# A change to a kernel

A Trainium2 kernel in raw Bass for eight cores. Each change is traced through the code before it is run; then its result is given, and at the end why.

## The reference

~~~python
import jax, jax.numpy as jnp
from jax import lax
import numpy as np
D_MODEL = 1024
BATCH = 4
SEQ = 4096
DEPTH = 1
CHUNK = 64
Q_BLOCK = 128
HEAD_DIM = 64
ROPE_THETA = 10000.0
EPS = 1e-6
N_DIFF_HEADS = 4
DIFF_V_DIM = 2 * HEAD_DIM
DIFF_QK = N_DIFF_HEADS * 2 * HEAD_DIM
DIFF_V = N_DIFF_HEADS * DIFF_V_DIM
N_FOX_HEADS = 8
FOX_W = N_FOX_HEADS * HEAD_DIM
MIX_W = DIFF_V + FOX_W
PROJ_WIDTHS = (DIFF_QK, DIFF_QK, DIFF_V, FOX_W, FOX_W, FOX_W, N_FOX_HEADS)
D_IN = sum(PROJ_WIDTHS)
N_GROUPS = 4
EXPERTS_PER_GROUP = 4
N_EXPERTS = N_GROUPS * EXPERTS_PER_GROUP
TOP_K_IN_GROUP = 2
D_EXPERT = D_MODEL // 2
def _rmsnorm(x, g):
    xf = x.astype(jnp.float32)
    y = xf * lax.rsqrt(jnp.mean(xf * xf, axis=-1, keepdims=True) + EPS)
    return (y * g.astype(jnp.float32)).astype(x.dtype)
def _rotate_half(x):
    x1, x2 = jnp.split(x, 2, axis=-1)
    return jnp.concatenate([-x2, x1], axis=-1)
def _rope(x, cos, sin):
    return (x * cos + _rotate_half(x) * sin).astype(x.dtype)
def _diff_attention(q1, q2, k1, k2, v, lam):
    S = q1.shape[2]
    scale = HEAD_DIM ** -0.5
    outs = []
    for blk in range(S // Q_BLOCK):
        q0, q1_end = blk * Q_BLOCK, (blk + 1) * Q_BLOCK
        t = np.arange(q0, q1_end)
        s = np.arange(q1_end)
        mask = (s[None, :] // CHUNK) <= (t[:, None] // CHUNK)
        def probs(q, k):
            logits = jnp.einsum('bhqd,bhkd->bhqk', q[:, :, q0:q1_end], k[:, :, :q1_end]).astype(jnp.float32) * scale
            return jax.nn.softmax(jnp.where(mask, logits, -jnp.inf), axis=-1)
        w = probs(q1, k1) - lam * probs(q2, k2)
        outs.append(jnp.einsum('bhqk,bhkd->bhqd', w.astype(v.dtype), v[:, :, :q1_end]))
    return jnp.concatenate(outs, axis=2)
def _forgetting_attention(q, k, v, cum_logf):
    S = q.shape[2]
    scale = HEAD_DIM ** -0.5
    outs = []
    for blk in range(S // Q_BLOCK):
        q0, q_end = blk * Q_BLOCK, (blk + 1) * Q_BLOCK
        t = np.arange(q0, q_end)
        s = np.arange(q_end)
        mask = s[None, :] <= t[:, None]
        logits = jnp.einsum('bhqd,bhkd->bhqk', q[:, :, q0:q_end], k[:, :, :q_end]).astype(jnp.float32) * scale
        logits = logits + cum_logf[:, :, q0:q_end, None] - cum_logf[:, :, None, :q_end]
        p = jax.nn.softmax(jnp.where(mask, logits, -jnp.inf), axis=-1)
        outs.append(jnp.einsum('bhqk,bhkd->bhqd', p.astype(v.dtype), v[:, :, :q_end]))
    return jnp.concatenate(outs, axis=2)
def _hier_moe(h, wg_r, bg_r, we_r, be_r, w_gate, w_up, w_down):
    g_logits = (h @ wg_r).astype(jnp.float32) + bg_r.astype(jnp.float32)
    g_probs = jax.nn.softmax(g_logits, axis=-1)
    g_w, g_idx = lax.top_k(g_probs, 1)
    e_logits = (h @ we_r).astype(jnp.float32) + be_r.astype(jnp.float32)
    e_logits = e_logits.reshape(-1, N_GROUPS, EXPERTS_PER_GROUP)
    sel = jnp.take_along_axis(e_logits, g_idx[:, :, None], axis=1)[:, 0]
    top_v, top_i = lax.top_k(sel, TOP_K_IN_GROUP)
    weights = g_w * jax.nn.softmax(top_v, axis=-1)
    expert_ids = g_idx * EXPERTS_PER_GROUP + top_i
    combine = jnp.sum(jax.nn.one_hot(expert_ids, N_EXPERTS, dtype=jnp.float32) * weights[:, :, None], axis=1)
    y = jnp.zeros_like(h)
    for e in range(N_EXPERTS):
        a = jax.nn.silu(h @ w_gate[e]) * (h @ w_up[e])
        y = y + combine[:, e:e + 1].astype(h.dtype) * (a @ w_down[e])
    return y
def setup_inputs(seed: int = 0) -> dict:
    key = jax.random.key(seed)
    ks = jax.random.split(key, 20)
    f32 = jnp.float32
    nrm = lambda k, shape, s: jax.random.normal(k, shape, f32) * s
    gain = lambda k, shape: 1.0 + 0.02 * jax.random.normal(k, shape, f32)
    return {
        "x": jax.random.normal(ks[0], (BATCH, SEQ, D_MODEL), f32),
        "norm_attn_g": gain(ks[1], (DEPTH, D_MODEL)),
        "w_in": nrm(ks[2], (DEPTH, D_MODEL, D_IN), D_MODEL ** -0.5),
        "b_forget": jax.random.uniform(ks[3], (DEPTH, N_FOX_HEADS), f32, 1.0, 4.0),
        "lambda_q1": nrm(ks[4], (DEPTH, HEAD_DIM), 0.1),
        "lambda_k1": nrm(ks[5], (DEPTH, HEAD_DIM), 0.1),
        "lambda_q2": nrm(ks[6], (DEPTH, HEAD_DIM), 0.1),
        "lambda_k2": nrm(ks[7], (DEPTH, HEAD_DIM), 0.1),
        "diff_norm_g": gain(ks[8], (DEPTH, DIFF_V_DIM)),
        "w_out": nrm(ks[9], (DEPTH, MIX_W, D_MODEL), MIX_W ** -0.5),
        "norm_ffn_g": gain(ks[10], (DEPTH, D_MODEL)),
        "router_group_w": nrm(ks[11], (DEPTH, D_MODEL, N_GROUPS), D_MODEL ** -0.5),
        "router_group_b": nrm(ks[12], (DEPTH, N_GROUPS), 0.01),
        "router_expert_w": nrm(ks[13], (DEPTH, D_MODEL, N_EXPERTS), D_MODEL ** -0.5),
        "router_expert_b": nrm(ks[14], (DEPTH, N_EXPERTS), 0.01),
        "w_gate": nrm(ks[15], (DEPTH, N_EXPERTS, D_MODEL, D_EXPERT), D_MODEL ** -0.5),
        "w_up": nrm(ks[16], (DEPTH, N_EXPERTS, D_MODEL, D_EXPERT), D_MODEL ** -0.5),
        "w_down": nrm(ks[17], (DEPTH, N_EXPERTS, D_EXPERT, D_MODEL), D_EXPERT ** -0.5),
        "norm_final_g": gain(ks[18], (D_MODEL,)),
    }
def reference(x, norm_attn_g, w_in, b_forget, lambda_q1, lambda_k1, lambda_q2, lambda_k2,
              diff_norm_g, w_out, norm_ffn_g, router_group_w, router_group_b,
              router_expert_w, router_expert_b, w_gate, w_up, w_down, norm_final_g):
    B, S, D = x.shape
    pos = jnp.arange(S, dtype=jnp.float32)
    inv_freq = 1.0 / (ROPE_THETA ** (jnp.arange(0, HEAD_DIM, 2, dtype=jnp.float32) / HEAD_DIM))
    ang = pos[:, None] * inv_freq[None, :]
    ang = jnp.concatenate([ang, ang], axis=-1)
    cos, sin = jnp.cos(ang), jnp.sin(ang)
    splits = [int(i) for i in np.cumsum(PROJ_WIDTHS)[:-1]]
    for l in range(DEPTH):
        lam_init = 0.8 - 0.6 * float(np.exp(-0.3 * l))
        h = _rmsnorm(x, norm_attn_g[l])
        proj = h @ w_in[l]
        q_d, k_d, v_d, q_f, k_f, v_f, f_logit = jnp.split(proj, splits, axis=-1)
        q_d = _rope(q_d.reshape(B, S, N_DIFF_HEADS, 2, HEAD_DIM).transpose(3, 0, 2, 1, 4), cos, sin)
        k_d = _rope(k_d.reshape(B, S, N_DIFF_HEADS, 2, HEAD_DIM).transpose(3, 0, 2, 1, 4), cos, sin)
        v_d = v_d.reshape(B, S, N_DIFF_HEADS, DIFF_V_DIM).transpose(0, 2, 1, 3)
        lam = (jnp.exp(jnp.sum(lambda_q1[l].astype(jnp.float32) * lambda_k1[l].astype(jnp.float32)))
               - jnp.exp(jnp.sum(lambda_q2[l].astype(jnp.float32) * lambda_k2[l].astype(jnp.float32)))
               + lam_init)
        o_d = _diff_attention(q_d[0], q_d[1], k_d[0], k_d[1], v_d, lam)
        o_d = _rmsnorm(o_d, diff_norm_g[l]) * (1.0 - lam_init)
        o_d = o_d.transpose(0, 2, 1, 3).reshape(B, S, DIFF_V).astype(x.dtype)
        to_heads = lambda t: t.reshape(B, S, N_FOX_HEADS, HEAD_DIM).transpose(0, 2, 1, 3)
        log_f = jax.nn.log_sigmoid(f_logit.astype(jnp.float32) + b_forget[l].astype(jnp.float32))
        cum_logf = jnp.cumsum(log_f.transpose(0, 2, 1), axis=-1)
        o_f = _forgetting_attention(to_heads(q_f), to_heads(k_f), to_heads(v_f), cum_logf)
        o_f = o_f.transpose(0, 2, 1, 3).reshape(B, S, FOX_W).astype(x.dtype)
        x = x + jnp.concatenate([o_d, o_f], axis=-1) @ w_out[l]
        hm = _rmsnorm(x, norm_ffn_g[l]).reshape(B * S, D)
        y = _hier_moe(hm, router_group_w[l], router_group_b[l], router_expert_w[l], router_expert_b[l],
                      w_gate[l], w_up[l], w_down[l])
        x = x + y.reshape(B, S, D)
    return _rmsnorm(x, norm_final_g)
~~~

## The kernel

This version passes the check below. Parts that the changes do not touch are left out, as marked.

~~~python
import numpy as np
import ml_dtypes
from contextlib import ExitStack
import concourse.bass as bass
import concourse.mybir as mybir
from concourse.bass_utils import run_bass_kernel_spmd
F32 = mybir.dt.float32
BF16 = mybir.dt.bfloat16
I32 = mybir.dt.int32
AF = mybir.ActivationFunctionType
ALU = mybir.AluOpType
AX = mybir.AxisListType
EPS = 1e-6
LAM_INIT = 0.8 - 0.6 * 1.0
NEXP = 16
CAP = 512
NSLOT = NEXP * CAP
# ... lines 18 to 21 left out
RING = 6
# ... lines 23 to 31 left out
    return js
def own_tile(tk):
    return 8 * (tk // 4) + tk % 4
def key_steps(i):
    m, second = i // 2, i % 2
# ... lines 37 to 44 stand in the diff
        ks = key_steps(i)
        for s, (kb, under) in enumerate(ks):
            masks += 1 if under else 0
            steps.append({"u": u, "d": d, "i": i, "s": s, "kb": kb, "mask": masks if under else 0,
                          "first": s == 0, "last": s == len(ks) - 1})
    last = {st["u"]: g for g, st in enumerate(steps) if st["last"]}
    return units, steps, last
def build():
    nc = bass.Bass("TRN2", target_bir_lowering=False)
    def din(name, shape, dt=F32):
        return nc.dram_tensor(name, list(shape), dt, kind="ExternalInput").ap()
    xb = din("xb", [4096, 1024])
    w_in = din("w_in", [1024, 3080])
    wkp_d = din("wkp", [1024, 512])
    wqp_d = din("wqp", [1024, 512])
    cos_d = din("cosp", [128, 4096])
# ... lines 61 to 67 stand in the diff
    tri_d = din("tri", [128, 128])
    onesf_d = din("onesf", [128, 128])
    g_attn = din("g_attn", [1, 1024])
    g_ffn = din("g_ffn", [1, 1024])
    g_fin = din("g_fin", [1, 1024])
    bfor = din("bfor", [1, 8])
    lam_d = din("lamv", [1, 256])
    dng = din("dng", [1, 128])
    w_out = din("w_out", [1024, 1024])
    rw_d = din("rw", [1024, 20])
    rb_d = din("rb", [1, 20])
    wg_d = din("wg", [16, 1024, 512])
    wu_d = din("wu", [16, 1024, 512])
    wd_d = din("wd", [16, 512, 1024])
    ebase_d = din("ebase", [128, 256])
    ustrict_d = din("ustrict", [128, 128], BF16)
    onesb_d = din("onesb", [128, 128], BF16)
    xs_d = nc.dram_tensor("xs_scratch", [NSLOT, 1024], BF16).ap()
# ... lines 86 to 89 left out
    ys_d = nc.dram_tensor("ys_scratch", [NSLOT, 1024], F32).ap()
    out = nc.dram_tensor("out", [2048, 1024], F32, kind="ExternalOutput").ap()
    with ExitStack() as es:
        uniq = [0]
        def sb(sc, name, shape, dt):
            uniq[0] += 1
            return sc.enter_context(nc.sbuf_tensor("s%d_%s" % (uniq[0], name), list(shape), dt))
        def sem(sc, name):
            uniq[0] += 1
            return sc.enter_context(nc.semaphore("m%d_%s" % (uniq[0], name)))
# ... lines 100 to 110 left out
        Otok = sb(es, "Otok", [128, 16, 1024], BF16)
        wo = nc.alloc_sbuf_tensor_at("wo_top", [128, 8, 1024], BF16, offset=SBUF_TOP - 16384)
        wo_in = sem(es, "wo_in")
        def mm_group(e, out_ap, pairs):
            n = len(pairs)
            for k, (l, r) in enumerate(pairs):
                last = e.matmul(out=out_ap, lhsT=l, rhs=r, start=(k == 0), stop=(k == n - 1))
            return last
        def w_cols(ap):
            return ap.rearrange("(c p) n -> p c n", p=128)
        def turn_weights(e, lo, hi):
            for k in range(lo, hi):
                ex = k // 3
                dst, w = ((wgb_d, wg_d), (wub_d, wu_d), (wdb_d, wd_d))[k % 3]
                e.dma_start(out=dst[ex].rearrange("(p a) n -> p (a n)", p=128),
# ... lines 126 to 133 stand in the diff
            for g in range(NS):
                e.wait_ge(s["scored"], g + 1)
# ... lines 136 to 150 stand in the diff
                for z in range(2):
                    kb = st["kb"] + k
                    mm = e.matmul(out=banks[2 * (g % 2) + z][:, k * 256:(k + 1) * 256],
# ... lines 154 to 161 stand in the diff
                e.wait_ge(s["powered"], g + 1)
        with ExitStack() as pf:
            KT = sb(pf, "KT", [128, 4, 4096], BF16)
            QT = sb(pf, "QT", [128, 4, 2048], BF16)
            V = sb(pf, "V", [128, 32, 4, 130], BF16)
# ... lines 167 to 169 left out
            with ExitStack() as ph:
                hT = sb(ph, "hT", [128, 8, 4096], BF16)
                with ExitStack() as sw:
                    xt = [Otok[:, 2 * i:2 * i + 2, :].rearrange("p a b -> p (a b)").bitcast(F32) for i in range(3)]
                    gb = Otok[:, 6:8, :].rearrange("p a b -> p (a b)").bitcast(F32)
                    wV = Otok[:, 8:12, :].rearrange("p a b -> p (a b)").rearrange("p (c n) -> p c n", c=8)
                    wQ = Otok[:, 12:16, :].rearrange("p a b -> p (a b)").rearrange("p (c n) -> p c n", c=8)
                    wK = sb(sw, "wK", [128, 8, 512], BF16)
                    wF = sb(sw, "wF", [128, 8, 8], BF16)
                    hb = [sb(sw, "hb%d" % i, [128, 1024], BF16) for i in range(2)]
                    ss = sb(sw, "ss", [128, 32], F32)
                    ct = sb(sw, "ct", [128, 512], F32)
                    sn = sb(sw, "sn", [128, 512], F32)
                    tAc, tAs, tBc, tBs = [eb[:, 2 * i:2 * i + 2, :, :].rearrange("p a b c -> p (a b c)") for i in range(4)]
                    rot = [[sb(sw, "rot%d%d" % (i, h), [128, 512], BF16) for h in range(2)] for i in range(2)]
                    x_in = [sem(sw, "x_in%d" % i) for i in range(3)]
                    squared = sem(sw, "squared")
                    rooted = sem(sw, "rooted")
                    rs_ok = sem(sw, "rs_ok")
                    hb_ok = sem(sw, "hb_ok")
                    turned = sem(sw, "turned")
                    hT_ok = sem(sw, "hT_ok")
                    idb_in = sem(sw, "idb_in")
                    gb_in = sem(sw, "gb_in")
                    bf_in = sem(sw, "bf_in")
                    wK_in = sem(sw, "wK_in")
                    wV_in = sem(sw, "wV_in")
                    wQ_in = sem(sw, "wQ_in")
                    wF_in = sem(sw, "wF_in")
                    trig_in = sem(sw, "trig_in")
                    half_done = sem(sw, "half_done")
                    half_used = sem(sw, "half_used")
                    roped = sem(sw, "roped")
                    moved = [sem(sw, "moved%d" % i) for i in range(2)]
# ... lines 204 to 210 stand in the diff
                        if blk % 2 == 0:
                            jobs += [(blk, "Q", p) for p in range(2)]
                    job_no = {j: k for k, j in enumerate(jobs)}
                    NJOB = len(jobs)
                    last_job = {blk: max(k for k, j in enumerate(jobs) if j[0] == blk) for blk in range(8)}
                    with nc.Block() as block:
                        @block.sync
                        def _(e):
                            def fetch(n):
# ... lines 220 to 227 stand in the diff
                                e.dma_start(out=ct[:], in_=cos_d[:, blk * 512:(blk + 1) * 512]).then_inc(trig_in, 16)
                                e.dma_start(out=sn[:], in_=sin_d[:, blk * 512:(blk + 1) * 512]).then_inc(trig_in, 16)
                            e.dma_start(out=identb[:], in_=identb_d).then_inc(idb_in, 16)
                            fetch(0)
                            e.dma_start(out=gb, in_=g_attn.broadcast_to([128, 1024])).then_inc(gb_in, 16)
# ... lines 233 to 235 left out
                            trig(0)
                            for n in range(3, 7):
                                fetch(n)
                            for blk in range(8):
                                for n in range(4 * blk + 7, min(4 * blk + 11, 32)):
# ... lines 241 to 247 stand in the diff
                                e.wait_ge(x_in[n % 3], 16 * (n // 3 + 1))
                                if n >= 2:
                                    e.wait_ge(turned, n - 1)
                                e.activation(out=hb[n % 2][:], in_=xt[n % 3], func=AF.Square,
                                             accum_out=ss[:, n:n + 1]).then_inc(squared, 1)
# ... lines 253 to 255 left out
                            def relocate(k):
                                blk, kind, p = jobs[k]
                                e.wait_ge(roped, 2 * k + 2)
                                for h in range(2):
                                    for z in range(2):
                                        for half in range(2):
                                            at = 64 * z + 32 * half
                                            dst = (KT[at:at + 32, 2 * p + h, blk * 512:(blk + 1) * 512] if kind == "K"
                                                   else QT[at:at + 32, 2 * p + h, (blk // 2) * 512:(blk // 2 + 1) * 512])
# ... lines 265 to 349 left out
                        def _(e):
                            def turn(n):
# ... lines 352 to 355 left out
                                for c in range(8):
                                    last = e.transpose(out=pTv[:, c * 128:(c + 1) * 128], in_=hb[n % 2][:, c * 128:(c + 1) * 128],
                                                       identity=identb[:])
                                last.then_inc(turned, 1)
# ... lines 360 to 395 left out
                wKf = sb(ph, "wKf", [128, 8, 512], BF16)
                wVf = Otok[:, 8:16, 512:1024]
                wQf = Otok[:, 0:8, 512:1024]
                wf_in = [sem(ph, "wf_in%d" % i) for i in range(3)]
                with ExitStack() as at:
# ... lines 401 to 407 stand in the diff
                    le = sb(at, "le", [128, 2], F32)
                    neglam = sb(at, "neglam", [128, 1], F32)
# ... lines 410 to 424 stand in the diff
                            e.dma_start(out=maskd, in_=maskd_d).then_inc(s["mask_in"], 16)
                            e.dma_start(out=lamt, in_=lam_d.broadcast_to([128, 256])).then_inc(lam_in, 16)
                            e.dma_start(out=gsc[:], in_=dng.broadcast_to([128, 128])).then_inc(gsc_in, 16)
                        @block.gpsimd
                        def _(e):
# ... lines 430 to 434 left out
                        def _(e):
                            e.wait_ge(s["dve_step"], 2)
                            e.activation(out=le[:], in_=ls[:], func=AF.Exp).then_inc(lam_exp, 1)
                            attn_act(e, s, PT)
                        @block.vector
                        def _(e):
                            done = [0]
                            def step(ins):
# ... lines 443 to 451 stand in the diff
                                e.tensor_scalar(out=A1[0], in0=b1[:, 0:128], scalar1=rr[:, 0:1], scalar2=None, op0=ALU.mult)
# ... lines 453 to 468 stand in the diff
                                step(e.tensor_scalar(out=ry[:].bitcast(I32), in0=ry[:].bitcast(I32), scalar1=-1.0,
                                                     scalar2=float(0x5F3759DF), op0=ALU.mult, op1=ALU.add))
                                for _ in range(3):
# ... lines 472 to 479 stand in the diff
                            for z in range(2):
                                step(e.scalar_tensor_tensor(out=lj, in0=lamt[:, z * 128:z * 128 + 64], scalar=1.0,
                                                            in1=lamt[:, z * 128 + 64:z * 128 + 128], op0=ALU.mult, op1=ALU.mult,
                                                            accum_out=ls[:, z:z + 1]))
                            e.wait_ge(lam_exp, 1)
                            step(e.tensor_tensor(out=neglam[:], in0=le[:, 1:2], in1=le[:, 0:1], op=ALU.subtract))
                            step(e.tensor_scalar(out=neglam[:], in0=neglam[:], scalar1=-LAM_INIT, scalar2=None, op0=ALU.add))
                            e.wait_ge(gsc_in, 16)
                            step(e.tensor_scalar(out=gsc[:], in0=gsc[:], scalar1=(1.0 - LAM_INIT) * 128.0 ** 0.5, scalar2=None, op0=ALU.mult))
                            e.wait_ge(s["mask_in"], 16)
# ... lines 490 to 505 stand in the diff
                                    for k in range(2):
                                        for q in range(2):
                                            at0 = z * 512 + k * 256 + q * 128
                                            mm = e.matmul(out=banks[4 + 2 * (u % 2) + z][:, q * 129:(q + 1) * 129],
                                                          lhsT=PT[:, g % RING, at0:at0 + 128], rhs=V[:, st["kb"] + k, st["d"], 0:129],
                                                          start=(st["first"] and k == 0 and q == 0), stop=(st["last"] and k == 1),
                                                          skip_group_check=True)
# ... lines 513 to 519 stand in the diff
                    wK, wV, wQ = wKf, wVf, wQf
                    zc = sb(fp, "zc", [128, 32, 8], F32)
                    zp = sb(fp, "zp", [128, 8, 8, 8], F32)
                    gs = sb(fp, "gs", [128, 4, 8], F32)
                    cz = sb(fp, "cz", [128, 8, 8], F32)
# ... lines 525 to 545 left out
                    with nc.Block() as block:
# ... lines 547 to 555 left out
                        def _(e):
# ... lines 557 to 560 left out
                            for k, (kind, blk, a) in enumerate(act_jobs):
# ... lines 562 to 567 left out
                                else:
                                    e.activation(out=QT[:, a, (blk // 2) * 512:(blk // 2 + 1) * 512], in_=bk, func=AF.Copy).then_inc(v_kept, 1)
# ... lines 570 to 573 left out
                        def _(e):
                            done = [0]
                            def step(ins):
                                done[0] += 1
                                ins.then_inc(dve_step, 1)
                                e.wait_ge(dve_step, done[0])
# ... lines 580 to 599 left out
                            def keep_k(k):
                                blk, d = k // 4, k % 4
                                e.wait_ge(k_done, k + 1)
                                e.tensor_copy(out=KT[:, d, blk * 512:(blk + 1) * 512], in_=banks[k % 4]).then_inc(k_kept, 1)
# ... lines 604 to 650 left out
                                    for d in range(4):
                                        other("Q", blk, d)
            with ExitStack() as at:
                PT = sb(at, "PTf", [128, RING, 1024], BF16)
                Vp = [sb(at, "Vp%d" % i, [128, 32, 130], BF16) for i in range(2)]
# ... lines 656 to 661 stand in the diff
                        e.dma_start(out=maskf[:], in_=maskf_d).then_inc(s["mask_in"], 16)
                    @block.gpsimd
                    def _(e):
                        e.dma_start(out=wo[:], in_=w_cols(w_out)).then_inc(wo_in, 16)
                        turn_weights(e, 34, 48)
                    @block.scalar
                    def _(e):
                        attn_act(e, s, PT)
                    @block.vector
                    def _(e):
                        def weigh(u):
                            d, i = units[u]
                            nk = 8 * (i // 2) + (8 if i % 2 else 6)
                            if u >= 2:
                                e.wait_ge(s["valued"], last_of[u - 2] + 1)
# ... lines 677 to 680 left out
                        def evac(u):
                            d, i = units[u]
                            ob = banks[4 + u % 4]
                            e.wait_ge(s["valued"], last_of[u] + 1)
                            e.reciprocal(out=rr[:], in_=ob[:, 64:260:65]).then_inc(s["dve_step"], 1)
                            e.wait_ge(s["dve_step"], u + 1)
                            for z in range(2):
                                for q in range(2):
                                    o0 = (2 * z + q) * 65
                                    last = e.tensor_scalar(out=Otok[:, 2 * i + q, 512 + d * 128 + z * 64:512 + d * 128 + z * 64 + 64],
                                                           in0=ob[:, o0:o0 + 64], scalar1=rr[:, 2 * z + q:2 * z + q + 1],
                                                           scalar2=None, op0=ALU.mult)
                            last.then_inc(s["evacuated"], 1)
                            e.wait_ge(s["evacuated"], u + 1)
                        weigh(0)
                        e.wait_ge(s["mask_in"], 16)
# ... lines 697 to 703 stand in the diff
                                    if st["u"] + 1 < NU:
                                        weigh(st["u"] + 1)
                        evac(NU - 1)
                    @block.tensor
                    def _(e):
# ... lines 709 to 715 stand in the diff
                                    e.wait_ge(s["evacuated"], u - 3)
                            for k in range(2):
                                for z in range(2):
                                    for q in range(2):
                                        at0 = z * 512 + k * 256 + q * 128
                                        o0 = (2 * z + q) * 65
                                        mm = e.matmul(out=banks[4 + u % 4][:, o0:o0 + 65], lhsT=PT[:, g % RING, at0:at0 + 128],
                                                      rhs=Vp[u % 2][:, st["kb"] + k, z * 65:(z + 1) * 65],
                                                      start=(st["first"] and k == 0 and z == 0 and q == 0),
                                                      stop=(st["last"] and k == 1), skip_group_check=True)
# ... lines 726 to 732 stand in the diff
            x2 = sb(pc, "x2", [128, 16, 1024], F32)
            ovf = sb(pc, "ovf", [128, 1], I32)
            w12 = sb(pc, "w12", [128, 2, 16], F32)
            pos = sb(pc, "pos", [128, 2, 16], I32)
            comb = sb(pc, "comb", [128, 16, 16], F32)
            junk = sb(pc, "junkc", [128, 1024], BF16)
            ssc = sb(pc, "ssc", [128, 16], F32)
            with ExitStack() as c1:
# ... lines 741 to 750 left out
                def rt(name, shape):
                    return sb(c1, "rt_" + name, shape, F32)
                gmax = rt("gmax", [128, 16])
                gm = rt("gm", [128, 16, 4])
                gd = rt("gd", [128, 16, 4])
                gsum = rt("gsum", [128, 16])
                gw = rt("gw", [128, 16])
                pen = rt("pen", [128, 16, 4])
                EL = rt("EL", [128, 16, 16])
                EL2 = rt("EL2", [128, 16, 16])
                m12 = rt("m12", [128, 2, 16])
                oh = rt("oh", [128, 2, 16, 16])
                dd = rt("dd", [128, 16])
                slotf = rt("slotf", [128, 4, 16])
                okf = rt("okf", [128, 4, 16])
                psel = rt("psel", [128, 2, 4, 16])
                posf = rt("posf", [128, 2, 4])
                cmax = rt("cmax", [128, 1])
# ... lines 769 to 797 left out
                with nc.Block() as block:
# ... lines 799 to 851 left out
                    def _(e):
                        def scatter(m):
                            e.wait_ge(pos_ok, m + 1)
                            e.wait_ge(hmb_ok, 4 * m + 4)
                            for tk in range(4 * m, 4 * m + 4):
                                for k in range(2):
                                    e.indirect_dma_start(out=xs_d[:, :],
# ... lines 859 to 861 left out
                        e.reg_mov(bcreg, NSLOT - 1)
# ... lines 863 to 872 left out
                        def step(ins):
                            done[0] += 1
                            ins.then_inc(rt_step, 1)
                            e.wait_ge(rt_step, done[0])
# ... lines 877 to 947 left out
                    def _(e):
                        def turn_o(tk):
# ... lines 950 to 952 left out
                            for c in range(8):
                                last = e.transpose(out=pTv[:, c * 128:(c + 1) * 128], in_=Otok[:, tk, c * 128:(c + 1) * 128],
                                                   identity=identb[:])
                            last.then_inc(o_turned, 1)
# ... lines 957 to 963 left out
                        def turn_hm(tk):
                            e.wait_ge(hm_ok, tk + 1)
                            for k in range(2):
                                if tk >= 1:
                                    e.wait_ge(hm_kept, 2 * (tk - 1) + k + 1)
                                for c in range(4 * k, 4 * k + 4):
                                    last = e.transpose(out=banks[4 + k][:, (c % 4) * 128:(c % 4 + 1) * 128],
                                                       in_=hm32[tk % 2][:, c * 128:(c + 1) * 128], identity=identf[:])
                                last.then_inc(hm_turned, 1)
# ... lines 973 to 979 left out
                        def rank(m):
                            e.wait_ge(chosen, m + 1)
                            for tk in range(4 * m, 4 * m + 4):
                                last = mm_group(e, banks[3][:, tk * 16:(tk + 1) * 16],
                                                [(onesb[:], Mb[:, tp, :]) for tp in range(tk)] + [(ustrict[:], Mb[:, tk, :])])
                            last.then_inc(ranked, 1)
# ... lines 986 to 1004 left out
            with ExitStack() as c2:
# ... lines 1006 to 1008 left out
                hmT = Otok[:].rearrange("p a b -> p (a b)").rearrange("p (c t) -> p c t", c=8)
# ... lines 1010 to 1024 left out
                def sp_weights(e, s, ex, gu_each, dn_each):
                    b2 = ex % 2
# ... lines 1027 to 1029 left out
                    e.dma_start(out=wgb[b2][:], in_=w_cols(wgb_d[ex])).then_inc(s["wg_in"][b2], 16)
                    e.dma_start(out=wub[b2][:], in_=w_cols(wub_d[ex])).then_inc(s["wu_in"][b2], 16)
                    if ex >= 2:
                        e.wait_ge(s["downed"], dn_each * (ex - 1))
                    e.dma_start(out=wdb[b2][:], in_=w_cols(wdb_d[ex])).then_inc(s["wd_in"][b2], 16)
                def pe_gate_up(e, s, ex, ft, gq, rhs_of):
                    b2 = ex % 2
# ... lines 1037 to 1039 left out
                    mm_group(e, banks[bg][:], [(wgb[b2][:, c, ft * 128:(ft + 1) * 128], rhs_of(c)) for c in range(8)]).then_inc(s["gated"], 1)
                    if gq >= 2:
                        e.wait_ge(s["acted"], gq - 1)
                    mm_group(e, banks[bu][:], [(wub[b2][:, c, ft * 128:(ft + 1) * 128], rhs_of(c)) for c in range(8)]).then_inc(s["gated"], 1)
# ... lines 1044 to 1048 left out
                def dve_gate(e, s, b2, ft, gq):
                    e.wait_ge(s["silued"], gq + 1)
                    e.wait_ge(s["gated"], 2 * gq + 2)
                    e.tensor_tensor(out=aT[b2][:, ft, :], in0=sg[gq % 2][:], in1=banks[1 if gq % 2 == 0 else 3][:],
# ... lines 1053 to 1092 left out
                def sparse_sp(e):
                    e.dma_start(out=gbn[:], in_=g_fin.broadcast_to([128, 1024])).then_inc(g_in, 16)
                    for ex in range(NEXP):
                        if ex >= 2:
                            e.wait_ge(sp["gated"], 8 * (ex - 1))
                        e.dma_start_transpose(out=xgT[ex % 2][:], in_=xs_d[ex * CAP:(ex + 1) * CAP, :]).then_inc(xgT_in[ex % 2], 16)
                        sp_weights(e, sp, ex, 8, 8)
                    sp_final(e)
                def sparse_pool(e):
# ... lines 1102 to 1107 left out
                    e.reg_mov(bcreg, NSLOT - 1)
# ... lines 1109 to 1153 left out
                def sparse_pe(e):
                    for ex in range(NEXP):
                        b2 = ex % 2
                        e.wait_ge(xgT_in[b2], 16 * (ex // 2 + 1))
                        e.wait_ge(sp["wg_in"][b2], 16 * (ex // 2 + 1))
                        e.wait_ge(sp["wu_in"][b2], 16 * (ex // 2 + 1))
                        for ft in range(4):
                            pe_gate_up(e, sp, ex, ft, ex * 4 + ft, lambda c: xgT[b2][:, c, :])
                        e.wait_ge(sp["acted"], 4 * ex + 4)
                        e.wait_ge(sp["wd_in"][b2], 16 * (ex // 2 + 1))
                        for j in range(NJ):
                            y = ex * NJ + j
                            for hf in range(2):
                                if y >= 1:
                                    e.wait_ge(sp["y_a"] if hf else sp["y_v"], y)
                                mm_group(e, banks[4 + hf][:], [(aT[b2][:, ft, j * 128:(j + 1) * 128], wdb[b2][:, ft, hf * 512:(hf + 1) * 512])
# ... lines 1170 to 1212 left out
                def dense_pe(e):
                    for tk in range(16):
# ... lines 1215 to 1218 left out
                        for c in range(8):
                            last = e.transpose(out=pTv[:, c * 128:(c + 1) * 128], in_=xg[tk % 4][:, c * 128:(c + 1) * 128], identity=identb[:])
                        last.then_inc(dm_turned, 1)
                    e.wait_ge(dm_kept, 16)
                    for ex in range(NEXP):
                        b2 = ex % 2
                        for tb in range(4):
                            if tb == 0:
                                e.wait_ge(de["wg_in"][b2], 16 * (ex // 2 + 1))
                                e.wait_ge(de["wu_in"][b2], 16 * (ex // 2 + 1))
                                e.wait_ge(de["wd_in"][b2], 16 * (ex // 2 + 1))
# ... lines 1230 to 1232 left out
                            for tt in range(4):
                                for hf in range(2):
# ... lines 1235 to 1237 left out
                                    mm_group(e, banks[4 + y % 4][:], [(aT[b2][:, ft, tt * 128:(tt + 1) * 128], wdb[b2][:, ft, hf * 512:(hf + 1) * 512])
# ... lines 1239 to 1294 left out
def _masks(hf):
# ... lines 1296 to 1298 left out
    md = np.zeros((128, 2, 4, 256), np.float32)
    mf = np.zeros((128, 2, 4, 256), np.float32)
# ... lines 1301 to 1306 left out
    return (md.reshape(128, 2, 1024).astype(ml_dtypes.bfloat16),
            mf.reshape(128, 2, 1024).astype(ml_dtypes.bfloat16))
# ... lines 1309 to 1317 left out
def prep(inputs):
    f32 = np.float32
    x = np.asarray(inputs["x"], f32)
    w_in = np.ascontiguousarray(np.asarray(inputs["w_in"], f32)[0])
    def half_cols(w):
        return np.ascontiguousarray(w.reshape(1024, 2, 4, 2, 32).transpose(0, 1, 3, 2, 4).reshape(1024, 512))
    cosT, sinT = _const_tables()
    common = {
# ... lines 1326 to 1332 stand in the diff
        "onesf": np.ones((128, 128), f32),
        "onesb": np.ones((128, 128), f32).astype(ml_dtypes.bfloat16),
        "ustrict": np.triu(np.ones((128, 128), f32), 1).astype(ml_dtypes.bfloat16),
        "ebase": np.ascontiguousarray(np.broadcast_to((np.arange(16, dtype=f32) * CAP)[None, None, :], (128, 16, 16)).reshape(128, 256)),
        "g_attn": np.asarray(inputs["norm_attn_g"], f32).reshape(1, 1024),
# ... lines 1338 to 1353 left out
    for c in range(8):
        b, hf = c // 2, c % 2
        order = core_order(hf)
        md, mf = _masks(hf)
        m = dict(common)
        m["xb"] = np.ascontiguousarray(x[b][order])
        m["cosp"] = np.ascontiguousarray(cosT[:, order])
        m["sinp"] = np.ascontiguousarray(sinT[:, order])
        m["prior"] = _prior(hf)
        m["maskd"] = md
        m["maskf"] = mf
        in_maps.append(m)
    return in_maps
def kernel(**inputs):
# ... lines 1368 to 1370 left out
    out = np.zeros((4, 4096, 1024), np.float32)
# ... lines 1372 to 1375 left out
~~~

## The check

Each version is built for the chip and then run in the instruction-level simulator with its race detector on. The run must end, and the outputs must be finite and agree with the reference within bounds. A version can fail by a data race, a semaphore race, a deadlock, NaN or inf, wrong values, a read of memory that it has not written, or a refusal by the build. The simulator fills memory that was never written with NaN and refuses most reads of bytes that still belong to an earlier tile.

## Change 1, to the kernel above

~~~diff
--- before.py
+++ after.py
@@ -37,8 +37,8 @@
     b = 8 * m
     first = [(b + 2, True), (b + 6, True), (b, False), (b + 4, False)] if second else [(b, True), (b + 4, True)]
     return first + [(k, False) for k in range(0, b, 2)]
-def attention_steps():
-    units = [(d, i) for d in range(4) for i in range(8)]
+def attention_steps(order):
+    units = [(d, i) for d in range(4) for i in order]
     steps = []
     masks = 0
     for u, (d, i) in enumerate(units):
@@ -61,7 +61,6 @@
     sin_d = din("sinp", [128, 4096])
     maskd_d = din("maskd", [128, 2, 1024], BF16)
     maskf_d = din("maskf", [128, 2, 1024], BF16)
-    zeros_d = din("zeros", [128, 1024], BF16)
     prior_d = din("prior", [1, 64])
     identb_d = din("identb", [128, 128], BF16)
     identf_d = din("identf", [128, 128])
@@ -126,8 +125,9 @@
                             in_=w[ex].rearrange("(p a) n -> p (a n)", p=128)).then_inc(turned16[ex], 16)
         def x_rows(n):
             return xb[n * 128:(n + 1) * 128, :]
-        units, steps, last_of = attention_steps()
-        NU, NS = len(units), len(steps)
+        rising = attention_steps(range(8))
+        paired = attention_steps([7, 0, 6, 1, 5, 2, 4, 3])
+        NU, NS = len(rising[0]), len(rising[1])
         def attn_sems(sc):
             return {n: sem(sc, n) for n in ("mask_in", "scored", "powered", "masked", "valued", "weighted", "evacuated", "dve_step")}
         def attn_act(e, s, PT):
@@ -136,15 +136,13 @@
                 if g >= RING:
                     e.wait_ge(s["valued"], g - RING + 1)
                 e.activation(out=PT[:, g % RING, :], in_=pairs[g % 2][:, :], func=AF.Exp, scale=0.125).then_inc(s["powered"], 1)
-        def attn_mask(e, s, PT, mask, g):
-            st = steps[g]
+        def attn_mask(e, s, PT, mask, st, g):
             k2 = 2 * st["s"]
             e.wait_ge(s["powered"], g + 1)
             v = PT[:, g % RING, :].rearrange("p (z k q) -> p z k q", z=2, k=2)
             mk = mask[:, st["i"] % 2, k2 * 256:(k2 + 2) * 256].rearrange("p (k q) -> p k q", k=2)
             e.tensor_tensor(out=v, in0=v, in1=mk.unsqueeze(1).broadcast_to([128, 2, 2, 256]), op=ALU.min).then_inc(s["masked"], 1)
-        def attn_scores(e, s, KT, QT, g):
-            st = steps[g]
+        def attn_scores(e, s, KT, QT, st, g):
             if g >= 2:
                 e.wait_ge(s["powered"], g - 1)
             for k in range(2):
@@ -154,8 +152,7 @@
                                   lhsT=KT[64 * z:64 * z + 64, st["d"], kb * 128:(kb + 1) * 128],
                                   rhs=QT[64 * z:64 * z + 64, st["d"], st["i"] * 256:(st["i"] + 1) * 256], start=True, stop=True)
             mm.then_inc(s["scored"], 1)
-        def attn_ready(e, s, g):
-            st = steps[g]
+        def attn_ready(e, s, st, g):
             if st["mask"]:
                 e.wait_ge(s["masked"], st["mask"])
             else:
@@ -204,7 +201,6 @@
                     v_done = sem(sw, "v_done")
                     v_kept = sem(sw, "v_kept")
                     f_done = sem(sw, "f_done")
-                    xs_clear = sem(sw, "xs_clear")
                     jobs = []
                     for blk in range(8):
                         jobs += [(blk, "K", p) for p in range(2)]
@@ -220,8 +216,6 @@
                                 if n >= 3:
                                     e.wait_ge(hb_ok, n - 2)
                                 e.dma_start(out=xt[n % 3], in_=x_rows(n)).then_inc(x_in[n % 3], 16)
-                                for r in (2 * n, 2 * n + 1):
-                                    e.dma_start(out=xs_d[r * 128:(r + 1) * 128, :], in_=zeros_d).then_inc(xs_clear, 16)
                             def trig(blk):
                                 if blk >= 1:
                                     e.wait_ge(half_used, 4 * (last_job[blk - 1] + 1))
@@ -241,7 +235,6 @@
                                     fetch(n)
                                 if blk + 1 < 8:
                                     trig(blk + 1)
-                            e.wait_ge(xs_clear, 16 * (NSLOT // 128))
                         @block.scalar
                         def _(e):
                             def squares(n):
@@ -401,7 +394,6 @@
                     PT = sb(at, "PT", [128, RING, 1024], BF16)
                     spare = eb[:].rearrange("p a b c -> p (a b c)")
                     maskd = spare[:, 0:1024].bitcast(BF16).rearrange("p (a b) -> p a b", a=2)
-                    zer = spare[:, 1024:1536].bitcast(BF16)
                     lamt = spare[:, 1536:1792]
                     lj = spare[:, 1792:1856]
                     ls = sb(at, "ls", [128, 2], F32)
@@ -410,15 +402,16 @@
                     gsc = sb(at, "gsc", [128, 128], F32)
                     rr = sb(at, "rr", [128, 4], F32)
                     A1 = [spare[:, 1536 + 128 * q:1664 + 128 * q] for q in range(2)]
-                    oc = [spare[:, 1792 + 128 * q:1920 + 128 * q] for q in range(2)]
+                    oc = [spare[:, 1024 + 128 * q:1152 + 128 * q] for q in range(4)]
                     sj = sb(at, "sj", [128, 128], BF16)
-                    sq = sb(at, "sq", [128, 2], F32)
-                    ry = sb(at, "ry", [128, 2], F32)
-                    rt = sb(at, "rt", [128, 2], F32)
+                    sq = sb(at, "sq", [128, 4], F32)
+                    ry = sb(at, "ry", [128, 4], F32)
+                    rt = sb(at, "rt", [128, 4], F32)
                     s = attn_sems(at)
                     lam_in = sem(at, "lam_in")
                     gsc_in = sem(at, "gsc_in")
                     lam_exp = sem(at, "lam_exp")
+                    units, steps, last_of = paired
                     with nc.Block() as block:
                         @block.sync
                         def _(e):
@@ -443,9 +436,9 @@
                                 done[0] += 1
                                 ins.then_inc(s["dve_step"], 1)
                                 e.wait_ge(s["dve_step"], done[0])
-                            def evac(u):
-                                d, i = units[u]
+                            def combine(u):
                                 b1, b2 = banks[4 + 2 * (u % 2)], banks[5 + 2 * (u % 2)]
+                                o2 = oc[2 * (u % 2):2 * (u % 2) + 2]
                                 e.wait_ge(s["valued"], last_of[u] + 1)
                                 e.reciprocal(out=rr[:, 0:2], in_=b1[:, 128:258:129])
                                 step(e.reciprocal(out=rr[:, 2:4], in_=b2[:, 128:258:129]))
@@ -453,16 +446,15 @@
                                 e.tensor_scalar(out=A1[1], in0=b1[:, 129:257], scalar1=rr[:, 1:2], scalar2=None, op0=ALU.mult)
                                 step(e.tensor_scalar(out=rr[:, 2:4], in0=rr[:, 2:4], scalar1=neglam[:, 0:1], scalar2=None, op0=ALU.mult))
                                 for q in range(2):
-                                    last = e.scalar_tensor_tensor(out=oc[q], in0=b2[:, q * 129:q * 129 + 128], scalar=rr[:, 2 + q:3 + q],
+                                    last = e.scalar_tensor_tensor(out=o2[q], in0=b2[:, q * 129:q * 129 + 128], scalar=rr[:, 2 + q:3 + q],
                                                                   in1=A1[q], op0=ALU.mult, op1=ALU.add)
                                 last.then_inc(s["evacuated"], 1)
                                 e.wait_ge(s["evacuated"], u + 1)
-                                for q in range(2):
+                            def normalise(u):
+                                for q in range(4):
                                     last = e.scalar_tensor_tensor(out=sj[:], in0=oc[q], scalar=1.0, in1=oc[q],
                                                                   op0=ALU.mult, op1=ALU.mult, accum_out=sq[:, q:q + 1])
-                                    if q == 0:
-                                        step(last)
-                                step(last)
+                                    step(last)
                                 step(e.tensor_scalar(out=sq[:], in0=sq[:], scalar1=128.0 * EPS, scalar2=None, op0=ALU.add))
                                 step(e.tensor_scalar(out=ry[:].bitcast(I32), in0=sq[:].bitcast(I32), scalar1=1, scalar2=None,
                                                      op0=ALU.logical_shift_right))
@@ -472,8 +464,9 @@
                                     step(e.tensor_tensor(out=rt[:], in0=ry[:], in1=ry[:], op=ALU.mult))
                                     step(e.scalar_tensor_tensor(out=rt[:], in0=rt[:], scalar=-0.5, in1=sq[:], op0=ALU.mult, op1=ALU.mult))
                                     step(e.scalar_tensor_tensor(out=ry[:], in0=rt[:], scalar=1.5, in1=ry[:], op0=ALU.add, op1=ALU.mult))
-                                for q in range(2):
-                                    last = e.scalar_tensor_tensor(out=Otok[:, 2 * i + q, d * 128:(d + 1) * 128], in0=oc[q],
+                                for q in range(4):
+                                    d, i = units[u - 1 + q // 2]
+                                    last = e.scalar_tensor_tensor(out=Otok[:, 2 * i + q % 2, d * 128:(d + 1) * 128], in0=oc[q],
                                                                   scalar=ry[:, q:q + 1], in1=gsc[:], op0=ALU.mult, op1=ALU.mult)
                                 step(last)
                             e.wait_ge(lam_in, 16)
@@ -490,16 +483,19 @@
                             for g in range(NS):
                                 st = steps[g]
                                 if st["mask"]:
-                                    attn_mask(e, s, PT, maskd, g)
+                                    attn_mask(e, s, PT, maskd, st, g)
                                     if st["s"] == 1 and st["u"] >= 1:
-                                        evac(st["u"] - 1)
-                            evac(NU - 1)
+                                        combine(st["u"] - 1)
+                                        if st["u"] % 2 == 0:
+                                            normalise(st["u"] - 1)
+                            combine(NU - 1)
+                            normalise(NU - 1)
                         @block.tensor
                         def _(e):
                             def value(g):
                                 st = steps[g]
                                 u = st["u"]
-                                attn_ready(e, s, g)
+                                attn_ready(e, s, st, g)
                                 if st["first"] and u >= 2:
                                     e.wait_ge(s["evacuated"], u - 1)
                                 for z in range(2):
@@ -513,7 +509,7 @@
                                 mm.then_inc(s["valued"], 1)
                             for g in range(NS + LAG):
                                 if g < NS:
-                                    attn_scores(e, s, KT, QT, g)
+                                    attn_scores(e, s, KT, QT, steps[g], g)
                                 if g >= LAG:
                                     value(g - LAG)
                 with ExitStack() as fp:
@@ -656,6 +652,7 @@
                 maskf = sb(at, "maskf", [128, 2, 1024], BF16)
                 rr = sb(at, "rrf", [128, 4], F32)
                 s = attn_sems(at)
+                units, steps, last_of = rising
                 with nc.Block() as block:
                     @block.sync
                     def _(e):
@@ -697,7 +694,7 @@
                         for g in range(NS):
                             st = steps[g]
                             if st["mask"]:
-                                attn_mask(e, s, PT, maskf, g)
+                                attn_mask(e, s, PT, maskf, st, g)
                                 if st["s"] == 1:
                                     if st["u"] >= 1:
                                         evac(st["u"] - 1)
@@ -709,7 +706,7 @@
                         def value(g):
                             st = steps[g]
                             u = st["u"]
-                            attn_ready(e, s, g)
+                            attn_ready(e, s, st, g)
                             if st["first"]:
                                 e.wait_ge(s["weighted"], u + 1)
                                 if u >= 4:
@@ -726,7 +723,7 @@
                             mm.then_inc(s["valued"], 1)
                         for g in range(NS + LAG):
                             if g < NS:
-                                attn_scores(e, s, KT, QT, g)
+                                attn_scores(e, s, KT, QT, steps[g], g)
                             if g >= LAG:
                                 value(g - LAG)
         with ExitStack() as pc:
@@ -1326,7 +1323,6 @@
         "w_in": w_in,
         "wqp": half_cols(w_in[:, 0:512]),
         "wkp": half_cols(w_in[:, 512:1024]),
-        "zeros": np.zeros((128, 1024), ml_dtypes.bfloat16),
         "identb": np.eye(128, dtype=f32).astype(ml_dtypes.bfloat16),
         "identf": np.eye(128, dtype=f32),
         "tri": np.triu(np.ones((128, 128), f32)),
~~~

### Trace

1. The diff, in order.
 - `attention_steps(order)`: units now follow a given order of `i`; masks and steps are counted in that order.
 - `zeros_d` input is dropped.
 - Two schedules, `rising` and `paired`; `NU, NS` come from `rising`.
 - `attn_mask`, `attn_scores`, `attn_ready` take `st` as an argument.
 - Semaphore `xs_clear`, the two clearing DMAs per `fetch`, and the closing wait are dropped.
 - `zer` is dropped; `oc` moves to `spare[:, 1024:1536]` with four tiles; `sq`, `ry`, `rt` widen to 4 columns.
 - `evac` becomes `combine` (per unit) and `normalise` (per two units).
 - Differential phase uses `paired`, forgetting phase uses `rising`.
 - `prep` drops `"zeros"`.

2. Schedules. `key_steps(0)` gives 2 steps, `key_steps(1)` gives 4, and `key_steps(7)` (b=24) gives 4+12=16. Each `order` is a permutation of 0..7, so both lists hold 32 units and the same number of steps. `NU` and `NS` serve both. Names are rebound before each Block: `units, steps, last_of = paired`, later `= rising`. A Block body traced at decoration or at Block exit sees the right list. Mask numbers are counted in the list in use, and `attn_ready` waits on `st["mask"]` from that same list.

3. Space in `spare`, counted in fp32 words. `maskd` holds 0..1023. `oc[q]` holds 1024+128q, so 1024..1535. `A1` holds 1536..1791, and `lj` 1792..1855. The old `oc` reached 2047, so the extent does not grow. `A1` overlays `lamt`, but the lambda products that read `lamt` are stepped before any `combine`. The four-tile `oc` touches nothing live.

4. Does the pairing read the right tiles? At unit 1's step s=1, `combine(0)` fills oc[0:2]; 1%2 is 1, so no normalising. At unit 2, `combine(1)` fills oc[2:4], then `normalise(1)` runs: q=0,1 use `units[0]` (i=7), q=2,3 use `units[1]` (i=0). A middle trip: unit 16 runs `combine(15)` and `normalise(15)` over units 14 and 15. At unit 31 `combine(30)` runs alone; after the loop come `combine(31)` and `normalise(31)`. All 32 units are written once, with `Otok[:, 2 * i + q % 2, ...]` following each unit's own i.

5. Ordering on VectorE. The Trainium skill warns that the drain does not make a same-engine read-after-write safe. `combine` waits on `dve_step` after the second reciprocal and after the negated scalars, and on `evacuated` after the two `oc` writes. Each square sum is now stepped individually, so `sj` and `sq` are settled before reuse. The final `step(last)` ends the `oc` and `ry` reads before the next `combine` writes oc[0:2]. ScalarE's `wait_ge(s["dve_step"], 2)` still counts the two lambda products. No unordered access here.

6. Could the short i=0 unit deadlock? Let unit u start at g0. VectorE masks g0 and g0+1, then `combine(u-1)` waits for `valued` g0. The mask of g0+1 needs activation g0+1, which waits for `valued` g0+1-6+1 = g0-4. TensorE's `value(g0-1)` needs only masks before g0, already applied, and for unit u-1's first step `evacuated` u-2, meaning `combine(u-3)`, done during unit u-2. If LAG is at least 2, `scores(g0+1)` precedes `value(g0-1)` in the loop; if it is less, `value(g0-1)` comes first and needs no later mask. Each wait points back. Banks 4+2*(u%2) and the next are reused at u only after `evacuated` u-1, so `combine(u-2)` has read them.

7. The dropped clearing. Before, each of 32 fetches wrote two 128-row blocks, 64 blocks, exactly NSLOT = 16*512 = 8192 rows of `xs_d`, and `xs_clear` was waited to 16*64 = 1024. Who writes those rows now? The remaining printed writer is `scatter(m)`, `indirect_dma_start(out=xs_d[:, :]`, over 16 token tiles and k in 0,1: 16*2*128 = 4096 rows at most. At least 4096 of 8192 rows have no writer. `zer`, the other name suggestive of zeroes, is removed and has no printed use.

8. Who reads them? `sparse_sp` issues `dma_start_transpose(out=xgT[ex % 2][:], in_=xs_d[ex * CAP:(ex + 1) * CAP, :])` for every ex, the full 512 rows each, all 8192 in total. With 4096 assignments over 16 experts the mean fill is 256 of 512, and no distribution fills all. So whenever the sparse path runs, the transposes read unwritten scratch rows. The code selecting sparse or dense is left out; the CAP of twice the mean suggests sparse for ordinary inputs.

9. Would the unwritten content reach `out`? A slot is a column of `xgT`, hence a moving column of gate and up, a column of `aT`, and an output partition of the down product. A NaN in one slot therefore stays in that slot's row of `ys_d`. The gather by `pos` should take only filled rows; its exact lines are left out. Final values may thus be finite, yet the read itself is of memory the kernel never wrote, with NaN running through TensorE, Silu and `ys_d` on the way.

10. Weighing. The reordered attention, the paired normalising and the new `oc` place close on `evacuated` and `dve_step`. The fault that remains is the removed clear: on every schedule the transposing DMA reads at least half of `xs_d` unwritten. The forecast is failure by that read, with NaN along the way as the nearest alternative reading, and a pass only if confinement to unused slots is tolerated.

Verdict before the run: it reads memory that it has not written, or goes out of bounds (chance of passing: 24 in 100).

### Result

The version produced NaN or inf.

~~~text
NonfiniteError: xs_scratch has 180224 nan elements, 34.375%
~~~

## Trying a fix

Steps 7 and 8 found it. 180224 / 0.34375 = 524288 = 512*1024, one `dma_start_transpose` over `xs_scratch`; 180224 / 1024 = 176 unfilled rows, so this expert holds 336. The dropped clearing DMAs set it off; the repair restores them, their source and their wait.

~~~diff
--- before.py
+++ after.py
@@ -62,4 +62,5 @@
     maskd_d = din("maskd", [128, 2, 1024], BF16)
     maskf_d = din("maskf", [128, 2, 1024], BF16)
+    zeros_d = din("zeros", [128, 1024], BF16)
     prior_d = din("prior", [1, 64])
     identb_d = din("identb", [128, 128], BF16)
@@ -202,4 +203,5 @@
                     v_kept = sem(sw, "v_kept")
                     f_done = sem(sw, "f_done")
+                    xs_clear = sem(sw, "xs_clear")
                     jobs = []
                     for blk in range(8):
@@ -217,4 +219,6 @@
                                     e.wait_ge(hb_ok, n - 2)
                                 e.dma_start(out=xt[n % 3], in_=x_rows(n)).then_inc(x_in[n % 3], 16)
+                                for r in (2 * n, 2 * n + 1):
+                                    e.dma_start(out=xs_d[r * 128:(r + 1) * 128, :], in_=zeros_d).then_inc(xs_clear, 16)
                             def trig(blk):
                                 if blk >= 1:
@@ -236,4 +240,5 @@
                                 if blk + 1 < 8:
                                     trig(blk + 1)
+                            e.wait_ge(xs_clear, 16 * (NSLOT // 128))
                         @block.scalar
                         def _(e):
@@ -1324,4 +1329,5 @@
         "wqp": half_cols(w_in[:, 0:512]),
         "wkp": half_cols(w_in[:, 512:1024]),
+        "zeros": np.zeros((128, 1024), ml_dtypes.bfloat16),
         "identb": np.eye(128, dtype=f32).astype(ml_dtypes.bfloat16),
         "identf": np.eye(128, dtype=f32),
~~~

The 32 fetches again write 64 blocks, all 8192 rows, and the wait for 1024 ends them before any scatter. Unfilled slots then read zero. The clear takes no SBUF and one semaphore, as in the passing kernel. The run had already got through the paired attention without a race report; only wrong values there could still be hidden, and the recount of `combine` and `normalise` shows none. A pass is very likely. Chance of passing: 95 in 100.

The patched version passed the check.

The run confirms that the clear removes the non-finite read and that the paired attention agrees with the reference in the simulator; the patched version was not run on a chip. The patch cures the fault, since every row again has a writer before it is read. It gives up one part of the change: the dropped `zeros` input, clearing DMAs, `xs_clear` and closing wait return. No hunk was tested alone.

## Why change 1 failed

The deciding rule is the checker's: never-written memory holds NaN, and a non-finite source of a DMA such as this `dma_start_transpose` stops the run, whether or not its result is used. Before the change the zero blocks, waited for before the Block ended, protected every slot that no token filled.

A chip has no NaN fill; scratch would hold stale bytes. Provided the gather, left out, takes only filled rows, the output there is likely unharmed (not run).

The trace in hindsight. The cause was reached; the form was missed. Steps 7 and 8 decided it.

Step 10 and the verdict point to the right rows but give the wrong form: the checker reported NaN elements, which step 10 kept only as "the nearest alternative reading". Step 9 is not borne out in "NaN running through TensorE, Silu and `ys_d`": the run stopped at a read of the scratch rows themselves, before any of them.

The recounts of steps 2, 3, 4, 6 and 7 hold. Step 8's 256 is a mean over experts, so a fuller slice, as in the first try's count, does not contradict it.

The message names no instruction; the 512 rows worked out from its count make it very likely that the sparse path ran, which step 8 drew from CAP. Step 9 rests on the left-out gather lines, and step 6 on an unprinted LAG. The patched version keeps the reordered attention, so what steps 4, 5 and 6 conclude about it holds in the simulator.

To carry over. When a change drops the clearing of a scratch buffer, count the rows the remaining writers reach against the rows each later read takes; a scatter into fixed-capacity slots leaves holes that a whole-slice read picks up, even if their results are never used.
